# A change to a kernel

A Trainium2 kernel in Tile for eight cores. Each change is traced through the code before it is run; then its result is given, and at the end why.

## The inputs

From the reference program:

~~~python
D_MODEL = 1024
BATCH = 1
SEQ = 1024
DEPTH = 1
DSA_PATTERNS = ((128, 1), (512, 4), (2048, 16))
DSA_GROUPS = 3
DSA_HEADS = 8
DSA_HEAD_DIM = 64
DSA_WIDTH = DSA_HEADS * DSA_HEAD_DIM
DSA_BLOCK = 128
ROPE_THETA = 10000.0
GDN_HEADS = 8
GDN_KEY_DIM = 64
GDN_VAL_DIM = 64
GDN_K_WIDTH = GDN_HEADS * GDN_KEY_DIM
GDN_V_WIDTH = GDN_HEADS * GDN_VAL_DIM
GDN_CONV = 4
GDN_CHUNK = 64
NORM_EPS = 1e-6
IN_SIZES = (
    DSA_GROUPS * 3 * DSA_WIDTH,
    DSA_WIDTH,
    2 * GDN_K_WIDTH + GDN_V_WIDTH,
    GDN_V_WIDTH,
    GDN_HEADS,
    GDN_HEADS,
    D_MODEL,
    D_MODEL,
)
IN_WIDTH = sum(IN_SIZES)
kernel_name = 'hybrid_dilated_attn_gated_deltanet_block'
_drawn_inputs = setup_float32
def setup_float32(seed: int = 0) -> dict:
    key = jax.random.key(0)
    ks = jax.random.split(key, 12)
    f32 = jnp.float32
    x = jax.random.normal(ks[0], (BATCH, SEQ, D_MODEL), f32)
    norm_w = 1.0 + 0.05 * jax.random.normal(ks[1], (DEPTH, D_MODEL), f32)
    w_in = jax.random.normal(ks[2], (DEPTH, D_MODEL, IN_WIDTH), f32) * D_MODEL ** -0.5
    conv_w = jax.random.normal(ks[3], (DEPTH, GDN_CONV, 2 * GDN_K_WIDTH + GDN_V_WIDTH), f32) * GDN_CONV ** -0.5
    a_log = jnp.log(jax.random.uniform(ks[4], (DEPTH, GDN_HEADS), f32, 1.0, 16.0))
    dt_bias = 0.5 * jax.random.normal(ks[5], (DEPTH, GDN_HEADS), f32)
    gdn_norm_w = 1.0 + 0.05 * jax.random.normal(ks[6], (DEPTH, GDN_VAL_DIM), f32)
    w_up_a = jax.random.normal(ks[7], (DEPTH, DSA_WIDTH, D_MODEL), f32) * DSA_WIDTH ** -0.5
    w_up_b = jax.random.normal(ks[8], (DEPTH, GDN_V_WIDTH, D_MODEL), f32) * GDN_V_WIDTH ** -0.5
    w_out = jax.random.normal(ks[9], (DEPTH, D_MODEL, D_MODEL), f32) * D_MODEL ** -0.5
    final_norm_w = 1.0 + 0.05 * jax.random.normal(ks[10], (D_MODEL,), f32)
    return {'x': x, 'norm_w': norm_w, 'w_in': w_in, 'conv_w': conv_w, 'a_log': a_log,
            'dt_bias': dt_bias, 'gdn_norm_w': gdn_norm_w, 'w_up_a': w_up_a, 'w_up_b': w_up_b,
            'w_out': w_out, 'final_norm_w': final_norm_w}
def setup_float32(seed=0):
    import zlib
    import numpy as np
    out = dict(_drawn_inputs(seed))
    spreads = {}
    factors = {'gdn_norm_w': 3.654}
    for name, (base, spread) in spreads.items():
        noise = np.random.default_rng([zlib.crc32(name.encode()), seed]).standard_normal(out[name].shape)
        drawn = base * np.exp(spread * noise) if base else spread * noise
        out[name] = jnp.asarray(drawn.astype(out[name].dtype))
    for name, factor in factors.items():
        out[name] = (out[name] * factor).astype(out[name].dtype)
    return out
def setup_inputs():
    return {k: jnp.asarray(v).astype(jnp.bfloat16) for k, v in setup_float32(0).items()}
~~~

## The kernel

This version passes the check below. Parts that the changes do not touch are left out, as marked.

~~~python
import numpy as np
import ml_dtypes
import concourse.bass as bass
from concourse import mybir
from concourse.libnrt import PhysicalAddress, logical_to_physical_core_id
from concourse.replica_groups import get_dma_mask_from_physical
BF = mybir.dt.bfloat16
F32 = mybir.dt.float32
AF = mybir.ActivationFunctionType
ALU = mybir.AluOpType
GROUPS = [list(range(8))]
EPS = 1e-6
def input_shard_spec():
    return {}
def _consts():
    p = np.arange(128)[:, None]
    f = np.arange(128)[None, :]
    same = (p // 64) == (f // 64)
    ident = (p == f).astype(np.float32)
# ... lines 20 to 26 left out
    ml = (same & (p <= f)).astype(np.float32)
# ... lines 28 to 58 left out
def kernel(tc, ins, outs):
# ... lines 60 to 62 left out
    cb_d = nc.inline_tensor(cbn, "cbf")
    cs_d = nc.inline_tensor(csn, "ccs")
    cf_d = nc.inline_tensor(cfn, "cf32")
    sel_d = nc.inline_tensor(seln, "csel")
    id_d = nc.inline_tensor(idn, "cid")
    w_in = ins["w_in"]
    x_d = ins["x"]
    pid = nc.partition_id()
    from contextlib import ExitStack
    es = ExitStack()
    with es:
        cp = es.enter_context(tc.sbuf_pool(name="const", bufs=1))
        wk = es.enter_context(tc.sbuf_pool(name="work", bufs=1))
        pp = es.enter_context(tc.psum_pool(name="ps", bufs=1))
        def ps(tag, bufs, dt=F32, name=None):
            n = 512 if dt == F32 else 1024
            return pp.tile([128, n], dt, tag=tag, bufs=bufs, name=name or tag)
        CB = cp.tile([128, cbn.shape[1]], BF, name="CB")
        CF = cp.tile([128, cfn.shape[1]], F32, name="CF")
        CS = cp.tile([128, 2048], BF, name="CS")
        X = cp.tile([128, 1024], BF, name="X")
        ident = cp.tile([128, 128], BF, name="ident")
# ... lines 85 to 94 stand in the diff
            w = cp.tile([128, 8, 128], BF, name=f"W{i}")
            for j, off in enumerate((off1, off2)):
                nc.sync.dma_start(
                    out=w[:, :, j * 64:(j + 1) * 64],
                    in_=w_in[0, :, bass.ds(pid * 64 + off, 64)].rearrange("(k p) c -> p k c", p=128))
            WT.append(w)
        def dsa(g, t):
            return g * 1536 + t * 512
# ... lines 103 to 109 stand in the diff
                              in_=ins["conv_w"][0, :, bass.ds(pid * 64 + off, 64)].rearrange("j c -> c j"))
        adt = cp.tile([128, 2], BF, name="adt")
        nc.sync.dma_start(out=adt[:, 0:1], in_=ins["a_log"][0:1, bass.ds(pid, 1)].broadcast_to([128, 1]))
# ... lines 113 to 146 stand in the diff
        bf2 = CB[:, 10 * 128:]
        gsel = bf2[:, 0:32]
        gs = [bf2[:, 32 + r * 128:32 + (r + 1) * 128] for r in range(4)]
        lti, ltr = CF[:, 0:128], CF[:, 128:256]
# ... lines 151 to 156 stand in the diff
        hT = [cp.tile([128, 8, 512 + 128 * b], BF, name=f"hT{b}") for b in range(2)]
        F = [hT[b][:, :, 0:512] for b in range(2)]
        hTa = cp.tile([128, 2, 640], BF, name="hTa")
# ... lines 160 to 174 stand in the diff
            for kc in range(8):
                nc.tensor.transpose(pt[:, kc * 128:(kc + 1) * 128], xs[:, kc * 128:(kc + 1) * 128], ident[:])
            pv = pt[:].rearrange("p (k b t) -> p k b t", k=8, b=2)
            for b in range(2):
                nc.vector.tensor_tensor(hv[b], pv[:, :, b, :], nwt[:].unsqueeze(2).broadcast_to([128, 8, 64]), ALU.mult)
            pb = ps("mm", 2)
            for kc in range(8):
                nc.tensor.matmul(v3(pb[0:16, 0:128], 2), wba[:, kc, :], hTa[:, :, kc * 64:kc * 64 + 64], start=(kc == 0), stop=(kc == 7))
            nc.scalar.activation(hTo[1][0:16, 512:640], pb[0:16, 0:128], AF.Copy)
            nc.vector.tensor_tensor(hTo[1][32:48, 512:640], pb[0:16, 0:128], hTo[1][0:16, 512:640], ALU.subtract)
            with tc.collective(replica_groups=GROUPS, shared_outs=[hT[0][:], hT[1][:]], sems=2) as cc:
                for b in range(2):
                    inc = cc.remote_dma_broadcast_einops(hT[b][:], hTo[b], remote_sem=cc.sems[b], repeat="R p f -> S p R f")
                for b in range(2):
                    cc.wait_inc(cc.sems[b], inc, acquire=[hT[b][:]])
        def proj(i, b):
            p_ = ps("mm", 2)
            for kc in range(8):
                nc.tensor.matmul(v3(p_[:], 8), WT[i - 1][:, kc, :], hT[b][:, :, kc * 64:(kc + 1) * 64],
                                 start=(kc == 0), stop=(kc == 7))
            return p_
        def v3(ap, a):
            return ap.rearrange("p (a b) -> p a b", a=a)
# ... lines 198 to 206 left out
        qT = cp.tile([64, 1024], BF, name="qT")
        gnw = cp.tile([128, 1], F32, name="gnw")
        ba = cp.tile([128, 8, 2], F32, name="ba")
        pba = {}
        def gdn_consts():
            nc.vector.tensor_scalar(cwf[:, 0:4], cwt[:, 0:4], 0.5, None, ALU.mult)
            nc.vector.tensor_scalar(cwf[0:64, 4:8], cwt[0:64, 4:8], 0.5, None, ALU.mult)
            nc.vector.tensor_scalar(gnw[64:128, :], gnwt[64:128, :], 0.5, None, ALU.mult)
            for j in range(4):
                nc.vector.tensor_scalar(dcw[:, j, :], ident, cwf[:, j:j + 1], None, ALU.mult)
                nc.vector.tensor_scalar(dcw[0:64, 4 + j, 0:64], ident[0:64, 0:64], cwf[0:64, 4 + j:5 + j], None, ALU.mult)
        def gdn_proj(b):
            cs = b * 512
# ... lines 220 to 227 left out
            p_ = ps("mm", 2)
# ... lines 229 to 234 left out
        gg = cp.tile([128, 8], F32, name="gg")
        beta = cp.tile([128, 8], F32, name="beta")
        eG = cp.tile([128, 8], F32, name="eG")
        eGr = cp.tile([128, 8], F32, name="eGr")
        def gdn_gates():
# ... lines 240 to 251 left out
            nc.vector.tensor_tensor(y[:], y[:], y2[:], ALU.add)
            nc.vector.tensor_scalar(gg[:], y[:], nea[:], -1.0, ALU.mult, ALU.mult)
            nc.scalar.activation(beta[:], ba[:, :, 0], AF.Tanh, scale=0.5)
            nc.vector.tensor_scalar(beta[:], beta[:], 0.5, 0.5, ALU.mult, ALU.add)
            pg = ps("gd", 3)
            nc.tensor.matmul(pg[:, 0:8], lti, gg[:], start=True, stop=True)
            nc.tensor.matmul(pg[:, 8:16], ltr, gg[:], start=True, stop=True)
            nc.scalar.activation(eG[:], pg[:, 0:8], AF.Exp)
            nc.scalar.activation(eGr[:], pg[:, 8:16], AF.Exp)
        def bc(ap, n):
            return ap.unsqueeze(2).broadcast_to([ap.shape[0], ap.shape[1], n])
        og = cp.tile([128, 1024], BF, name="og")
        S = [None]
        def gdn_half(b):
            cs = b * 512
            pr = slice(4 * b, 4 * b + 4)
            for (dst, rows, raw, j0) in ((sil, 128, craw1, 0), (qT, 64, craw2, 4)):
                pc = ps("gd", 3)
                for j in range(4):
                    nc.tensor.matmul(pc[0:rows, :], dcw[0:rows, j0 + j, 0:rows], raw[:, cs + j:cs + j + 512],
                                     start=(j == 0), stop=(j == 3))
# ... lines 273 to 324 stand in the diff
            pqk = ps("gd", 3)
# ... lines 326 to 344 stand in the diff
            nc.vector.tensor_copy(Q[0][:].rearrange("p a b -> p (a b)"), pt[:, 0:512])
            def mm4(lhs, rhs):
                o = ps("gd", 3)
                for p in range(4):
                    nc.tensor.matmul(o[:, p * 128:(p + 1) * 128], lhs[:, p, :], rhs[:, p, :], start=True, stop=True)
                return o
# ... lines 351 to 378 stand in the diff
                rw = slice(par * 64, par * 64 + 64)
                om = ps("gd", 3)
                for p in range(4):
                    nc.tensor.matmul(om[0:64, p * 64:(p + 1) * 64], UW[rw, p, 0:64], kd[rw, p, :], start=True, stop=True)
                    nc.tensor.matmul(om[0:64, 256 + p * 64:256 + (p + 1) * 64], kd[rw, p, :], UW[rw, p, 64:128], start=True, stop=True)
                mtv = MT[:].rearrange("p (a t) c -> p a t c", t=2)[:, :, par, :]
                div = dI[:].rearrange("p (a t) c -> p a t c", t=2)[:, :, par, :]
                bnv = Bn[:].rearrange("p (a t) c -> p a t c", t=2)[:, :, par, :]
                nc.vector.tensor_tensor(mtv, div, v3(om[0:64, 0:256], 4), ALU.subtract)
                nc.scalar.activation(bnv, v3(om[0:64, 256:512], 4), AF.Copy)
# ... lines 389 to 395 stand in the diff
                Sl.append(S[0])
                sn = wk.tile([64, 64], BF, name="Sst", bufs=18)
                if S[0] is None:
                    nc.vector.tensor_copy(sn[:], Bn[:, n, :])
                else:
                    sp_ = ps("gd", 3)
                    nc.tensor.matmul(sp_[0:64, 0:64], MT[:, n, :], S[0][:], start=True, stop=True)
                    nc.vector.tensor_tensor(sn[:], sp_[0:64, 0:64], Bn[:, n, :], ALU.add)
                S[0] = sn
            oo = ps("gd", 3)
            for p in range(4):
                nc.tensor.matmul(oo[64:128, p * 128:(p + 1) * 128], UW[:, p, 64:128], at[:, p * 128:(p + 1) * 128],
                                 start=(p == 0), stop=False, skip_group_check=True)
            for n in range(8):
# ... lines 410 to 426 stand in the diff
                nc.tensor.matmul(prb[64:128, p * 128:(p + 1) * 128], rob[:, p:p + 1].broadcast_to([128, 64]), ident[:],
                                 start=True, stop=True)
            nc.vector.tensor_tensor(og[64:128, cs:cs + 512], ozs[64:128, :], prb[64:128, :], ALU.mult)
        cosT, sinT = CS[:, 0:1024], CS[:, 1024:2048]
# ... lines 431 to 437 left out
        V0 = cp.tile([128, 8, 64], BF, name="V0")
        V12 = cp.tile([128, 8, 128], BF, name="V12")
        def rope(i, b):
            cs = b * 512
            p_ = proj(i, b)
            raw = wk.tile([128, 512], BF, bufs=2, name="raw")
            nc.scalar.activation(raw[:], p_[:], AF.Copy)
# ... lines 445 to 451 stand in the diff
                nc.vector.tensor_tensor(q2[64:128, cs:cs + 512], pr_[0:64, :], tcs[0:64, :], ALU.add)
                nc.vector.tensor_tensor(k2t[64:128, cs:cs + 512], pr_[64:128, :], tcs[64:128, :], ALU.add)
            else:
                nc.vector.tensor_tensor((qA if i == 3 else kA)[:, cs:cs + 512], pr_[:], tcs[:], ALU.add)
        def m4(ap, b, r):
            return ap[:, b * 512 + r:(b + 1) * 512:4]
        def dsa_v(b):
            cs = b * 512
            p_ = proj(6, b)
            tz = wk.tile([64, 512], BF, name="tza")
            nc.scalar.activation(tz[:], p_[0:64, :], AF.Tanh, scale=0.5)
            nc.vector.scalar_tensor_tensor(zsa[:, cs:cs + 512], tz[:], 1.0, p_[0:64, :], ALU.add, ALU.mult)
            nc.scalar.activation(vdz[64:128, cs:cs + 512], p_[64:128, :], AF.Copy)
            pt = ps("sc", 2, BF)
            for t in range(4):
                nc.tensor.transpose(pt[:, t * 64:(t + 1) * 64], vdz[64:128, cs + t * 128:cs + (t + 1) * 128], ident[64:128, 64:128])
            nc.vector.tensor_copy(V0[:, 4 * b:4 * b + 4, :], v3(pt[:, 0:256], 4))
            p_ = proj(7, b)
            nc.scalar.activation(v12[:, cs:cs + 512].rearrange("p (r a) -> p r a", r=4), p_[:].rearrange("p (a r) -> p r a", r=4), AF.Copy)
            pt = ps("sc", 2, BF)
            for r in range(4):
                nc.tensor.transpose(pt[:, r * 128:(r + 1) * 128], v12[:, cs + r * 128:cs + (r + 1) * 128], ident[:])
            nc.vector.tensor_copy(V12[:, 4 * b:4 * b + 4, :], v3(pt[:, 0:512], 4))
        def dsa_half(b):
            cs = b * 512
            m0 = wk.tile([128, 2, 4], F32, bufs=2, name="m0")
            m1 = wk.tile([128, 2, 4], F32, bufs=2, name="m1")
            nm = wk.tile([128, 8], F32, bufs=2, name="nm")
            Pt = {}
            for i in range(8):
                sc = ps("sc", 2)
                if i < 4:
                    n = 4 * b + i
                    lo = 128 if n == 0 else 0
                    w = 256 - lo
                    k0 = max(n - 1, 0) * 128
                    nc.tensor.matmul(sc[:, 0:w], qA[0:64, n * 128:(n + 1) * 128], kA[0:64, k0:k0 + w], start=True, stop=True)
                    stat = m0
                else:
                    r = i - 4
                    lo, w = (128, 256) if b == 0 else (0, 512)
                    o = 0
                    if b == 1:
                        nc.tensor.matmul(sc[:, 0:128], m4(qA[64:128], b, r), m4(kA[64:128], 0, r), start=True, stop=True)
                        o = 128
                    nc.tensor.matmul(sc[:, o:o + 128], m4(qA[64:128], b, r), m4(kA[64:128], b, r), start=True, stop=True)
                    nc.tensor.matmul(sc[:, o + 128:o + 256], m4(q2[64:128], b, r), m4(k2t[64:128], b, r), start=True, stop=True)
                    if b == 1:
                        nc.tensor.matmul(sc[:, 384:512], m4(q2[64:128], b, r), m4(k2t[64:128], 0, r), start=True, stop=True)
                    stat = m1
                c = i % 4
# ... lines 503 to 509 stand in the diff
            for m_, nm_ in ((m0, "mh0"), (m1, "mh1")):
                hl = wk.tile([128, 2, 2, 4], BF, name=nm_, bufs=2)
                nc.vector.tensor_copy(hl[:, :, 0, :], m_[:])
                nc.vector.tensor_tensor(hl[:, :, 1, :], m_[:], hl[:, :, 0, :], ALU.subtract)
                mh.append(hl)
            e1 = wk.tile([128, 4, 4, 4], BF, name="e1", bufs=2)
            e2 = wk.tile([128, 4, 4, 4], BF, name="e2", bufs=2)
            nc.vector.tensor_tensor(e1[:], mh[0][:].rearrange("p a b c -> p (a b) c").unsqueeze(2).broadcast_to([128, 4, 4, 4]),
                                    em1.unsqueeze(1).unsqueeze(3).broadcast_to([128, 4, 4, 4]), ALU.mult)
            nc.vector.tensor_tensor(e2[:], mh[1][:].rearrange("p a b c -> p (a b) c").unsqueeze(2).broadcast_to([128, 4, 4, 4]),
                                    em2.unsqueeze(1).unsqueeze(3).broadcast_to([128, 4, 4, 4]), ALU.mult)
            pw = ps("sc", 2)
# ... lines 522 to 525 left out
            po_ = wk.tile([128, 2, 2, 4], F32, name="po_", bufs=2)
            pwv = pw[:, 0:32].rearrange("p (f m h c) -> p m h f c", f=2, m=2, h=2)
            pws = wk.tile([128, 32], F32, name="pws", bufs=2)
            nc.vector.tensor_copy(pws[:], pw[:, 0:32])
            pwv = pws[:].rearrange("p (f m h c) -> p m h f c", f=2, m=2, h=2)
            for m_ in range(2):
                nc.vector.tensor_tensor(po_[:, m_, :, :], pwv[:, m_, 0], pwv[:, m_, 1], ALU.add)
            wt = wk.tile([128, 8], F32, bufs=2, name="wt")
            wtb = wk.tile([128, 8], BF, bufs=2, name="wtb")
            d = wk.tile([128, 8], F32, bufs=2, name="d")
            nc.vector.tensor_tensor(d[:, 0:4], po_[:, 0, 1], m0[:, 0], ALU.subtract)
            nc.vector.tensor_tensor(d[:, 4:8], po_[:, 0, 0], m1[:, 0], ALU.subtract)
            nc.scalar.activation(d[:], d[:], AF.Exp)
            nc.vector.tensor_tensor(d[:, 0:4], po_[:, 1, 1], d[:, 0:4], ALU.mult)
            nc.vector.tensor_tensor(d[:, 4:8], po_[:, 1, 0], d[:, 4:8], ALU.mult)
            nc.vector.tensor_tensor(d[:, 0:4], d[:, 0:4], m0[:, 1], ALU.add)
            nc.vector.tensor_tensor(d[:, 4:8], d[:, 4:8], m1[:, 1], ALU.add)
            nc.vector.tensor_scalar(d[:], d[:], 2.0, None, ALU.mult)
            nc.vector.reciprocal(wt[:], d[:])
            nc.vector.tensor_copy(wtb[:], wt[:])
            oT = ps("oT", 1)
            for i in range(8):
                pt, w = Pt[i]
                pT = ps("sc", 2, BF)
                for j in range(w // 128):
                    nc.tensor.transpose(pT[:, j * 128:(j + 1) * 128], pt[:, j * 128:(j + 1) * 128], ident[:])
                ptT = wk.tile([128, 512], BF, name="ptT", bufs=3)
                if i % 2 == 0:
                    nc.vector.tensor_copy(ptT[:, 0:w], pT[:, 0:w])
                else:
                    nc.scalar.activation(ptT[:, 0:w], pT[:, 0:w], AF.Copy)
                if i < 4:
                    n = 4 * b + i
                    kts = [V0[:, max(n - 1, 0) + j, :] for j in range(w // 128)]
                    o = oT[0:64, i * 128:(i + 1) * 128]
                else:
                    r = i - 4
                    o = oT[64:128, r:512:4]
                    if b == 0:
                        kts = [V12[:, r, 0:64], V12[:, r, 64:128]]
                    else:
                        kts = [V12[:, r, 0:64], V12[:, 4 + r, 0:64], V12[:, 4 + r, 64:128], V12[:, r, 64:128]]
                for j, vt in enumerate(kts):
                    nc.tensor.matmul(o, vt, ptT[:, j * 128:(j + 1) * 128], start=(i % 4 == 0 and j == 0),
                                     stop=(i % 4 == 3 and j == len(kts) - 1), skip_group_check=True)
            pb = ps("sc", 2)
            for i in range(4):
                nc.tensor.matmul(pb[0:64, i * 128:(i + 1) * 128], wtb[:, i:i + 1].broadcast_to([128, 64]), ident[:], start=True, stop=True)
                nc.tensor.matmul(pb[64:128, i:512:4], wtb[:, 4 + i:5 + i].broadcast_to([128, 64]), ident[:], start=True, stop=True)
            wb = wk.tile([128, 512], BF, name="wb")
            nc.scalar.activation(wb[:], pb[:], AF.Copy)
            tt = wk.tile([128, 512], BF, name="tt")
            nc.vector.tensor_tensor(tt[:], oT[:], wb[:], ALU.mult)
            t1 = wk.tile([64, 512], BF, name="t1")
            nc.vector.tensor_copy(t1[:], tt[64:128, :])
            nc.vector.tensor_tensor(t1[:], t1[:], tt[0:64, :], ALU.add)
            nc.vector.tensor_tensor(og[0:64, cs:cs + 512], t1[:], zsa[:, cs:cs + 512], ALU.mult)
# ... lines 583 to 590 stand in the diff
                        nc.tensor.matmul(v3(p_[:, c * 128:(c + 1) * 128], 2), wg[c4][:, kc, c * 128:(c + 1) * 128],
                                         hTa[:, :, kc * 64:kc * 64 + 64], start=(kc == 0), stop=(kc == 7))
                nc.scalar.activation(tg[:, c4 * 4:(c4 + 1) * 4, :].rearrange("p a b -> p (a b)"), p_[:], AF.Tanh, scale=0.5)
        EV = [cp.tile([128, 8, 64], BF, name=f"EV{b}") for b in range(2)]
        def exchange(b):
            with tc.collective(replica_groups=GROUPS, shared_outs=[EV[b][:]], sems=1) as cc:
                (r,) = cc.sems
                inc = cc.remote_dma_broadcast_einops(EV[b][:], v3(og[:, b * 512:(b + 1) * 512], 8), remote_sem=r,
                                                     rearrange="R P S F -> S P R F")
                cc.wait_inc(r, inc, acquire=[EV[b][:]])
        def tail(b):
            ev = EV[b]
            ya = ps("mm", 2)
            yb = ps("mm", 2)
# ... lines 605 to 626 stand in the diff
            nc.tensor.matmul(pf[:, 0:1], pairm, s1[:], start=True, stop=True)
# ... lines 628 to 634 stand in the diff
                for arm in tc.SwitchCoreId([mybir.EngineType.Pool]):
                    me = arm.logical % 8
                    base = arm.logical - me
                    ph = logical_to_physical_core_id(base, arm.node_id_4)
                    pa = PhysicalAddress.from_phys(ph)
                    cc.remote_dma(F[b][:, me, :], yo[:], remote_sem=r, pid=pa.pnc, routing_id=pa.rid,
# ... lines 641 to 643 left out
                                  for q in range(8))
                        cc.wait_inc(r, tot, acquire=[F[b]])
            for ch in range(2):
# ... lines 647 to 654 stand in the diff
        gdn_half(0)
        gdn_proj(1)
        gdn_half(1)
        for b in range(2):
# ... lines 659 to 666 stand in the diff
~~~

## The check

Each version is built for the chip and then run in the instruction-level simulator with its race detector on. The run must end, and the outputs must be finite and agree with the reference within bounds. A version can fail by a data race, a semaphore race, a deadlock, NaN or inf, wrong values, a read of memory that it has not written, or a refusal by the build. The simulator fills memory that was never written with NaN and refuses most reads of bytes that still belong to an earlier tile. Tile gives a tile its slot at its first write; tiles of one tag take their slots in the order in which the code first writes them, while other ready work may be reordered; a deadlock over slots is found when the kernel is built. The race detector takes semaphore waits and drains, with what follows from them, as order. Queue order serves between TensorE's matmuls and transposes, except in the row-tile case below; on another engine it does not order a compute instruction's write after an earlier compute instruction's read, whatever the distance. It also counts as data races, when nothing orders them, two engines on one PSUM bank and 32-partition quadrant, reads included; two matmuls from different row tiles of one tiling mode into one bank and quadrant; and two Pool instructions in which different Q7 cores both read or both write the same 16 partitions, the cores being counted from each operand's start partition. A wait on an engine's compute instruction covers its earlier compute instructions. Most reads of SBUF or PSUM bytes last written under another tensor's name are refused, padding included.

## Change 1, to the kernel above

~~~diff
--- before.py
+++ after.py
@@ -85,10 +85,10 @@
         selt = cp.tile([48, 2], BF, name="selt")
         nwt = cp.tile([128, 8], BF, name="nwt")
         wba = cp.tile([128, 8, 16], BF, name="wba")
+        nc.sync.dma_start(out=X[0:64, :], in_=x_d[0, bass.ds(pid * 64, 64), :])
+        nc.scalar.dma_start(out=X[64:128, :], in_=x_d[0, bass.ds(pid * 64 + 512, 64), :])
         nc.scalar.dma_start(out=ident[:], in_=id_d[:, :])
         nc.scalar.dma_start(out=nwt[:], in_=ins["norm_w"][0, :].rearrange("(k p) -> p k", p=128))
-        nc.sync.dma_start(out=X[0:64, :], in_=x_d[0, bass.ds(pid * 64, 64), :])
-        nc.scalar.dma_start(out=X[64:128, :], in_=x_d[0, bass.ds(pid * 64 + 512, 64), :])
         nc.sync.dma_start(out=wba[:], in_=w_in[0, :, 7168:7184].rearrange("(k p) c -> p k c", p=128))
         WT = []
         def load_w(i, off1, off2):
@@ -103,7 +103,6 @@
         load_w(1, 5632, 6144)
         load_w(2, 5120, 6656)
         nc.scalar.dma_start(out=selt[:], in_=sel_d[bass.ds(pid, 1), :, :].rearrange("o p c -> (o p) c"))
-        nc.scalar.dma_start(out=CB[:], in_=cb_d[:, :])
         cwt = cp.tile([128, 8], BF, name="cwt")
         for rows, c0, off in ((slice(0, 64), 0, 512), (slice(64, 128), 0, 1024), (slice(0, 64), 4, 0)):
             nc.sync.dma_start(out=cwt[rows, c0:c0 + 4],
@@ -113,34 +112,6 @@
         nc.sync.dma_start(out=adt[:, 1:2], in_=ins["dt_bias"][0:1, bass.ds(pid, 1)].broadcast_to([128, 1]))
         gnwt = cp.tile([128, 1], BF, name="gnwt")
         nc.sync.dma_start(out=gnwt[64:128, :], in_=ins["gdn_norm_w"][0, :].unsqueeze(1))
-        nc.sync.dma_start(out=CF[:], in_=cf_d[:, :])
-        load_w(3, dsa(0, 0), dsa(1, 0))
-        load_w(4, dsa(0, 1), dsa(1, 1))
-        nc.sync.dma_start(out=CS[:], in_=cs_d[:, :])
-        load_w(5, dsa(2, 0), dsa(2, 1))
-        load_w(6, 4608, dsa(0, 2))
-        load_w(7, dsa(1, 2), dsa(2, 2))
-        wg = {}
-        def load_wg(j):
-            wgj = wk.tile([128, 8, 512], BF, tag="wg", bufs=2, name="wg")
-            wg[j] = wgj
-            nc.sync.dma_start(out=wg[j][:], in_=w_in[0, :, 7184 + j * 512:7184 + (j + 1) * 512].rearrange("(k p) c -> p k c", p=128))
-        load_wg(0)
-        load_wg(1)
-        wup = cp.tile([128, 8, 1024], BF, name="wup")
-        nc.sync.dma_start(out=wup[0:64, :, :], in_=ins["w_up_a"][0].rearrange("(r p) c -> p r c", p=64))
-        nc.sync.dma_start(out=wup[64:128, :, :], in_=ins["w_up_b"][0].rearrange("(r p) c -> p r c", p=64))
-        wout = cp.tile([128, 8, 1024], BF, name="wout")
-        nc.sync.dma_start(out=wout[:], in_=ins["w_out"][0].rearrange("(k p) c -> p k c", p=128))
-        xo = cp.tile([128, 2, 512], BF, name="xo")
-        fw = cp.tile([128, 512], BF, name="fw")
-        for b in range(2):
-            for ch in range(2):
-                nc.sync.dma_start(out=xo[ch * 64:(ch + 1) * 64, b, :],
-                                  in_=x_d[0, bass.ds(pid * 64 + b * 512, 64), ch * 512:(ch + 1) * 512])
-        for ch in range(2):
-            nc.sync.dma_start(out=fw[ch * 64:(ch + 1) * 64, :],
-                              in_=ins["final_norm_w"][ch * 512:(ch + 1) * 512].unsqueeze(0).broadcast_to([64, 512]))
         I = lambda k: CB[:, k * 128:(k + 1) * 128]
         perm, u1, ml, md, mf = (I(k) for k in range(1, 6))
         amask = CB[:, 6 * 128:10 * 128]
@@ -151,6 +122,9 @@
         em1, em2 = CF[:, 256:260], CF[:, 260:264]
         pairm = CF[:, 264:392]
         nhalf = cp.tile([128, 16], F32, name="nhalf")
+        half = cp.tile([128, 4], F32, name="half")
+        nc.gpsimd.memset(half[:], 0.5)
+        warm = cp.tile([128, 1], F32, name="warm")
         nc.gpsimd.memset(nhalf[:], -0.5)
         onesb = cp.tile([128, 64], BF, name="onesb")
         nc.gpsimd.memset(onesb[:], 1.0)
@@ -160,15 +134,52 @@
         hTo = [hTa[:, 0, 0:512], hTa[:, 1, :]]
         nc.gpsimd.memset(hTa[:, 1, 512:640], 0.0)
         hv = [hTa[:, b, 0:512].rearrange("p (k t) -> p k t", k=8) for b in range(2)]
+        wg = {}
+        xo = cp.tile([128, 2, 512], BF, name="xo")
+        fw = cp.tile([128, 512], BF, name="fw")
+        wout = []
+        wup = []
+        def late_loads():
+            nc.scalar.activation(CB[0:1, 0:1], hTa[0:1, 1, 512:513], AF.Copy)
+            nc.sync.dma_start(out=CB[:], in_=cb_d[:, :])
+            nc.sync.dma_start(out=CF[:], in_=cf_d[:, :])
+            load_w(3, dsa(0, 0), dsa(1, 0))
+            load_w(4, dsa(0, 1), dsa(1, 1))
+            nc.sync.dma_start(out=CS[:], in_=cs_d[:, :])
+            load_w(5, dsa(2, 0), dsa(2, 1))
+            load_w(6, 4608, dsa(0, 2))
+            load_w(7, dsa(1, 2), dsa(2, 2))
+            def load_wg(j):
+                wgj = wk.tile([128, 8, 512], BF, tag="big", bufs=5, name=f"wg{j}")
+                wg[j] = wgj
+                nc.sync.dma_start(out=wg[j][:], in_=w_in[0, :, 7184 + j * 512:7184 + (j + 1) * 512].rearrange("(k p) c -> p k c", p=128))
+            for j in range(4):
+                load_wg(j)
+            for ch in range(2):
+                wt_ = wk.tile([128, 8, 512], BF, tag="big", bufs=5, name=f"wup{ch}")
+                wup.append(wt_)
+                for lo, wn in ((0, "w_up_a"), (64, "w_up_b")):
+                    nc.sync.dma_start(out=wt_[lo:lo + 64, :, :], in_=ins[wn][0, :, ch * 512:(ch + 1) * 512].rearrange("(r p) c -> p r c", p=64))
+            for ch in range(2):
+                wt_ = wk.tile([128, 8, 512], BF, tag="big", bufs=5, name=f"wout{ch}")
+                wout.append(wt_)
+                nc.sync.dma_start(out=wt_[:], in_=ins["w_out"][0, :, ch * 512:(ch + 1) * 512].rearrange("(k p) c -> p k c", p=128))
+            for b in range(2):
+                for ch in range(2):
+                    nc.sync.dma_start(out=xo[ch * 64:(ch + 1) * 64, b, :],
+                                      in_=x_d[0, bass.ds(pid * 64 + b * 512, 64), ch * 512:(ch + 1) * 512])
+            for ch in range(2):
+                nc.sync.dma_start(out=fw[ch * 64:(ch + 1) * 64, :],
+                                  in_=ins["final_norm_w"][ch * 512:(ch + 1) * 512].unsqueeze(0).broadcast_to([64, 512]))
         def prologue():
+            nc.scalar.activation(warm[:], half[:, 0:1], AF.Exp)
             xs = cp.tile([128, 1024], BF, name="xs")
             jx = wk.tile([128, 512], BF, tag="th", bufs=2, name="jx")
             jy = wk.tile([128, 512], BF, tag="tz", bufs=2, name="jy")
             ssx = cp.tile([128, 4], F32, name="ssx")
-            nc.scalar.activation(jx[:], X[:, 0:512], AF.Square, accum_out=ssx[:, 0:1])
-            nc.vector.tensor_tensor_reduce(jy[:], X[:, 512:1024], X[:, 512:1024], 1.0, 0.0, ALU.mult, ALU.add, ssx[:, 1:2])
+            nc.scalar.activation(jx[:], X[:, 0:512], AF.Square, scale=1.0 / 32, accum_out=ssx[:, 0:1])
+            nc.vector.tensor_tensor_reduce(jy[:], X[:, 512:1024], X[:, 512:1024], 1.0 / 1024, EPS, ALU.mult, ALU.add, ssx[:, 1:2])
             nc.vector.tensor_tensor(ssx[:, 2:3], ssx[:, 0:1], ssx[:, 1:2], ALU.add)
-            nc.vector.tensor_scalar(ssx[:, 2:3], ssx[:, 2:3], 1.0 / 1024, EPS, ALU.mult, ALU.add)
             nc.gpsimd.tensor_tensor(ssx[:, 3:4], ssx[:, 2:3], nhalf[:, 0:1], ALU.pow)
             nc.vector.tensor_scalar(xs[:], X[:], ssx[:, 3:4], None, ALU.mult)
             pt = ps("sc", 2, BF)
@@ -273,52 +284,56 @@
                 th = wk.tile([128, 512], BF, bufs=2, name="th")
                 nc.scalar.activation(th[0:rows, :], pc[0:rows, :], AF.Tanh)
                 nc.vector.scalar_tensor_tensor(dst[:, cs:cs + 512], th[0:rows, :], 1.0, pc[0:rows, :], ALU.add, ALU.mult)
-            sqk = wk.tile([64, 512], BF, name="sqk")
-            sqq = wk.tile([64, 512], BF, name="sqq")
+            sqk = wk.tile([64, 512], BF, bufs=1, name="sqk")
+            sqq = wk.tile([64, 512], BF, bufs=1, name="sqq")
             nc.vector.tensor_tensor(sqk[:], sil[0:64, cs:cs + 512], sil[0:64, cs:cs + 512], ALU.mult)
-            nc.gpsimd.tensor_tensor(sqq[:], qT[:, cs:cs + 512], qT[:, cs:cs + 512], ALU.mult)
-            gm = wk.tile([128, 4, 128], BF, name="gm")
-            nc.gpsimd.tensor_tensor(gm[:], ml.unsqueeze(1).broadcast_to([128, 4, 128]), bc(gg[:, pr], 128), ALU.mult)
+            nc.vector.tensor_tensor(sqq[:], qT[:, cs:cs + 512], qT[:, cs:cs + 512], ALU.mult)
+            gm = wk.tile([128, 4, 128], BF, bufs=1, name="gm")
+            for p in range(4):
+                nc.vector.tensor_scalar(gm[:, p, :], ml, gg[:, 4 * b + p:4 * b + p + 1], None, ALU.mult)
             gmf = gm[:].rearrange("p a b -> p (a b)")
             pe_ = ps("gd", 3)
             nc.tensor.matmul(pe_[:], u1, gmf, start=True, stop=True)
-            E = wk.tile([128, 512], BF, name="E")
+            E = wk.tile([128, 512], BF, bufs=2, name="E")
             nc.scalar.activation(E[:], pe_[:], AF.Exp)
+            Em = wk.tile([128, 512], BF, name="Em", bufs=2)
+            nc.gpsimd.tensor_tensor(v3(Em[:], 4), v3(E[:], 4), ml.unsqueeze(1).broadcast_to([128, 4, 128]), ALU.mult)
             pgb = ps("gd", 3)
             nc.tensor.matmul(pgb[0:64, :], onesb[:], gmf, start=True, stop=True)
-            eGb = wk.tile([64, 512], BF, name="eGb")
+            eGb = wk.tile([64, 512], BF, bufs=2, name="eGb")
             nc.scalar.activation(eGb[:], pgb[0:64, :], AF.Exp)
-            qd = wk.tile([64, 512], BF, name="qd")
+            qd = wk.tile([64, 512], BF, bufs=2, name="qd")
             nc.vector.tensor_tensor(qd[:], qT[:, cs:cs + 512], eGb[:], ALU.mult)
             pn = ps("gd", 3)
             for p in range(4):
                 nc.tensor.matmul(pn[:, p:p + 1], sqk[:, p * 128:(p + 1) * 128], onesb[0:64, 0:1], start=True, stop=True)
                 nc.tensor.matmul(pn[:, 4 + p:5 + p], sqq[:, p * 128:(p + 1) * 128], onesb[0:64, 0:1], start=True, stop=True)
-            vk = wk.tile([128, 4], F32, name="vk")
-            vq = wk.tile([128, 4], F32, name="vq")
-            rk = wk.tile([128, 4], F32, name="rk")
-            irk = wk.tile([128, 4], F32, name="irk")
-            cc_ = wk.tile([128, 4], F32, name="cc_")
+            vk = wk.tile([128, 4], F32, bufs=2, name="vk")
+            vq = wk.tile([128, 4], F32, bufs=2, name="vq")
+            rk = wk.tile([128, 4], F32, bufs=2, name="rk")
+            irk = wk.tile([128, 4], F32, bufs=2, name="irk")
+            cc_ = wk.tile([128, 4], F32, bufs=2, name="cc_")
             nc.vector.tensor_scalar(vk[:], pn[:, 0:4], EPS, None, ALU.add)
             nc.vector.tensor_scalar(vq[:], pn[:, 4:8], EPS, 64 * EPS, ALU.add, ALU.mult)
-            nc.gpsimd.tensor_tensor(rk[:], vk[:], nhalf[:, 0:4], ALU.pow)
-            nc.vector.tensor_tensor(irk[:], vk[:], rk[:], ALU.mult)
-            nc.vector.tensor_tensor(cc_[:], rk[:], rk[:], ALU.mult)
-            nc.vector.tensor_tensor(cc_[:], cc_[:], beta[:, pr], ALU.mult)
+            nc.gpsimd.tensor_tensor(irk[:], vk[:], half[:, 0:4], ALU.pow)
+            nc.vector.reciprocal(rk[:], vk[:])
+            nc.vector.tensor_tensor(cc_[:], rk[:], beta[:, pr], ALU.mult)
             pk = ps("gd", 3, BF)
             for p in range(4):
                 nc.tensor.transpose(pk[:, p * 128:(p + 1) * 128], sil[:, cs + p * 128:cs + (p + 1) * 128], ident[:])
             pk3 = v3(pk[:, 0:512], 4)
-            R = wk.tile([128, 4, 128], BF, name="R")
-            kd = wk.tile([128, 4, 64], BF, name="kd")
+            R = wk.tile([128, 4, 128], BF, bufs=2, name="R")
+            kd = wk.tile([128, 4, 64], BF, bufs=2, name="kd")
             nc.vector.tensor_tensor(R[:, :, 0:64], pk3[:, :, 0:64], bc(eG[:, pr], 64), ALU.mult)
-            nc.vector.tensor_tensor(R[:, :, 64:128], pk3[:, :, 64:128], bc(irk[:], 64), ALU.mult)
+            vt = wk.tile([128, 4, 64], BF, name="vt", bufs=2)
+            nc.scalar.activation(vt[:], pk3[:, :, 64:128], AF.Copy)
+            nc.gpsimd.tensor_tensor(R[:, :, 64:128], vt[:], bc(irk[:], 64), ALU.mult)
             nc.vector.tensor_tensor(kd[:], pk3[:, :, 0:64], bc(eGr[:, pr], 64), ALU.mult)
             pkk = ps("gd", 3)
             for p in range(4):
                 ks = sil[0:64, cs + p * 128:cs + (p + 1) * 128]
                 nc.tensor.matmul(pkk[:, p * 128:(p + 1) * 128], ks, ks, start=True, stop=True)
-            L = wk.tile([128, 4, 128], BF, name="L")
+            L = wk.tile([128, 4, 128], BF, bufs=2, name="L")
             for p in range(4):
                 nc.vector.scalar_tensor_tensor(L[:, p, :], pkk[:, p * 128:(p + 1) * 128], cc_[:, p:p + 1],
                                                E[:, p * 128:(p + 1) * 128], ALU.mult, ALU.mult)
@@ -326,19 +341,18 @@
             for p in range(4):
                 nc.tensor.matmul(pqk[:, p * 128:(p + 1) * 128], sil[0:64, cs + p * 128:cs + (p + 1) * 128],
                                  qT[:, cs + p * 128:cs + (p + 1) * 128], start=True, stop=True)
-            at = wk.tile([128, 512], BF, name="at")
-            nc.vector.tensor_tensor(at[:], pqk[:], E[:], ALU.mult)
-            nc.gpsimd.tensor_tensor(v3(at[:], 4), v3(at[:], 4), ml.unsqueeze(1).broadcast_to([128, 4, 128]), ALU.mult)
+            at = wk.tile([128, 512], BF, bufs=2, name="at")
+            nc.vector.tensor_tensor(at[:], pqk[:], Em[:], ALU.mult)
             b4 = lambda m: m.unsqueeze(1).broadcast_to([128, 4, 128])
             P = [None] * 5
             Q = [None] * 5
-            Fm = wk.tile([128, 4, 128], BF, name="Fm")
-            P[0] = wk.tile([128, 4, 128], BF, tag="P", bufs=2, name="P0")
-            Q[0] = wk.tile([128, 4, 128], BF, tag="Q", bufs=2, name="Q0")
+            Fm = wk.tile([128, 4, 128], BF, bufs=2, name="Fm")
+            P[0] = wk.tile([128, 4, 128], BF, tag="P", bufs=4, name="P0")
+            Q[0] = wk.tile([128, 4, 128], BF, tag="Q", bufs=4, name="Q0")
             nc.vector.tensor_tensor(P[0][:], L[:], b4(md), ALU.mult)
             nc.gpsimd.tensor_tensor(Fm[:], L[:], b4(mf), ALU.mult)
-            Xc = wk.tile([128, 4, 128], BF, name="Xa")
-            nc.gpsimd.tensor_tensor(Xc[:], P[0][:], b4(ident[:]), ALU.add)
+            Xc = wk.tile([128, 4, 128], BF, bufs=2, name="Xa")
+            nc.vector.tensor_tensor(Xc[:], P[0][:], b4(ident[:]), ALU.add)
             pt = ps("gd", 3, BF)
             for p in range(4):
                 nc.tensor.transpose(pt[:, p * 128:(p + 1) * 128], P[0][:, p, :], ident[:])
@@ -351,28 +365,28 @@
             f = lambda t_: t_[:].rearrange("p a b -> p (a b)")
             for m in range(4):
                 o = mm4(P[m], Q[m])
-                Q[m + 1] = wk.tile([128, 4, 128], BF, tag="Q", bufs=2, name="Qn")
+                Q[m + 1] = wk.tile([128, 4, 128], BF, tag="Q", bufs=4, name="Qn")
                 nc.scalar.activation(f(Q[m + 1]), o[:], AF.Copy)
                 if m < 3:
                     o = mm4(Q[m], P[m])
-                    P[m + 1] = wk.tile([128, 4, 128], BF, tag="P", bufs=2, name="Pn")
+                    P[m + 1] = wk.tile([128, 4, 128], BF, tag="P", bufs=4, name="Pn")
                     nc.scalar.activation(f(P[m + 1]), o[:], AF.Copy)
                 o = mm4(Q[m + 1], Xc)
-                Xn = wk.tile([128, 4, 128], BF, name=f"X{'ba'[m % 2]}")
+                Xn = wk.tile([128, 4, 128], BF, bufs=2, name=f"X{'ba'[m % 2]}")
                 nc.vector.tensor_tensor(f(Xn), o[:], f(Xc), ALU.add)
                 Xc = Xn
             o = mm4(Xc, R)
-            Y0 = wk.tile([128, 4, 128], BF, name="Y0")
+            Y0 = wk.tile([128, 4, 128], BF, bufs=1, name="Y0")
             nc.scalar.activation(f(Y0), o[:], AF.Copy)
             o = mm4(Fm, Y0)
-            R2 = wk.tile([128, 4, 128], BF, name="R2")
+            R2 = wk.tile([128, 4, 128], BF, bufs=1, name="R2")
             nc.vector.tensor_tensor(f(R2), o[:], f(R), ALU.add)
             o = mm4(Xc, R2)
-            UW = wk.tile([128, 4, 128], BF, name="UW")
+            UW = wk.tile([128, 4, 128], BF, bufs=2, name="UW")
             nc.vector.tensor_tensor(UW[:], v3(o[:], 4), bc(cc_[:], 128), ALU.mult)
-            MT = wk.tile([64, 8, 64], BF, name="MT")
-            Bn = wk.tile([64, 8, 64], F32, name="Bn")
-            dI = wk.tile([64, 8, 64], BF, name="dI")
+            MT = wk.tile([64, 8, 64], BF, bufs=2, name="MT")
+            Bn = wk.tile([64, 8, 64], F32, bufs=2, name="Bn")
+            dI = wk.tile([64, 8, 64], BF, bufs=1, name="dI")
             decs = v3(eGb[:], 8)[:, :, 63]
             nc.gpsimd.tensor_tensor(dI[:], ident[0:64, 0:64].unsqueeze(1).broadcast_to([64, 8, 64]), bc(decs, 64), ALU.mult)
             for par in range(2):
@@ -389,7 +403,7 @@
             oq = ps("gd", 3)
             for p in range(4):
                 nc.tensor.matmul(oq[0:64, p * 128:(p + 1) * 128], UW[:, p, 0:64], at[:, p * 128:(p + 1) * 128], start=True, stop=True)
-            Qt = wk.tile([64, 512], BF, name="Qt")
+            Qt = wk.tile([64, 512], BF, bufs=2, name="Qt")
             nc.vector.tensor_tensor(Qt[:], qd[:], oq[0:64, :], ALU.subtract)
             Sl = []
             for n in range(8):
@@ -410,17 +424,16 @@
                 if Sl[n] is not None:
                     nc.tensor.matmul(oo[64:128, n * 64:(n + 1) * 64], Sl[n][:], Qt[:, n * 64:(n + 1) * 64],
                                      start=False, stop=(n == 7), skip_group_check=True)
-            sqo = wk.tile([128, 512], BF, name="sqo")
+            sqo = wk.tile([128, 512], BF, bufs=1, name="sqo")
             nc.scalar.activation(sqo[64:128, :], oo[64:128, :], AF.Square)
             pso = ps("gd", 3)
             for p in range(4):
                 nc.tensor.matmul(pso[:, p:p + 1], sqo[64:128, p * 128:(p + 1) * 128], onesb[64:128, 0:1], start=True, stop=True)
-            ro = wk.tile([128, 4], F32, name="ro")
-            rob = wk.tile([128, 4], BF, name="rob")
+            ro = wk.tile([128, 4], F32, bufs=2, name="ro")
+            rob = wk.tile([128, 4], BF, bufs=2, name="rob")
             nc.vector.scalar_tensor_tensor(ro[:], pso[:, 0:4], 1.0 / 64, vq[:], ALU.mult, ALU.add)
-            nc.gpsimd.tensor_tensor(ro[:], ro[:], nhalf[:, 0:4], ALU.pow)
-            nc.vector.tensor_copy(rob[:], ro[:])
-            ozs = wk.tile([128, 512], BF, name="ozs")
+            nc.gpsimd.tensor_tensor(rob[:], ro[:], nhalf[:, 0:4], ALU.pow)
+            ozs = wk.tile([128, 512], BF, bufs=1, name="ozs")
             nc.vector.scalar_tensor_tensor(ozs[64:128, :], oo[64:128, :], gnw[64:128, :], zs[64:128, cs:cs + 512], ALU.mult, ALU.mult)
             prb = ps("gd", 3)
             for p in range(4):
@@ -445,7 +458,7 @@
             tcs = wk.tile([128, 512], BF, bufs=2, name="tcs")
             tsn = wk.tile([128, 512], BF, bufs=2, name="tsn")
             nc.vector.tensor_tensor(tsn[:], raw[:], sinT[:, cs:cs + 512], ALU.mult)
-            nc.gpsimd.tensor_tensor(tcs[:], raw[:], cosT[:, cs:cs + 512], ALU.mult)
+            nc.vector.tensor_tensor(tcs[:], raw[:], cosT[:, cs:cs + 512], ALU.mult)
             pr_ = ps("mm", 2)
             nc.tensor.matmul(pr_[:], perm, tsn[:], start=True, stop=True)
             if i == 5:
@@ -503,7 +516,7 @@
                 sm = wk.tile([128, 512], F32, tag="sm", bufs=2, name="sm")
                 nc.vector.tensor_tensor_reduce(sm[:, 0:w], sc[:, 0:w], amask[:, lo:lo + w], 0.125, -3e38, ALU.add, ALU.max, stat[:, 0, c:c + 1])
                 nc.vector.tensor_scalar(nm[:, i:i + 1], stat[:, 0, c:c + 1], -1.0, None, ALU.mult)
-                pt = wk.tile([128, 512], BF, name="pexp", bufs=9)
+                pt = wk.tile([128, 512], BF, name="pexp", bufs=4)
                 nc.scalar.activation(pt[:, 0:w], sm[:, 0:w], AF.Exp, bias=nm[:, i:i + 1], accum_out=stat[:, 1, c:c + 1])
                 Pt[i] = (pt, w)
             mh = []
@@ -583,8 +596,6 @@
         tg = cp.tile([128, 16, 128], BF, name="tg")
         def gates():
             for c4 in range(4):
-                if c4 >= 2:
-                    load_wg(c4)
                 p_ = ps("mm", 2)
                 for c in range(4):
                     for kc in range(8):
@@ -605,22 +616,22 @@
             for c in range(8):
                 for R in range(8):
                     for lo, y in ((0, ya), (64, yb)):
-                        nc.tensor.matmul(y[:, c * 64:(c + 1) * 64], wup[lo:lo + 64, R, c * 128:(c + 1) * 128],
+                        nc.tensor.matmul(y[:, c * 64:(c + 1) * 64], wup[c // 4][lo:lo + 64, R, c % 4 * 128:(c % 4 + 1) * 128],
                                          ev[lo:lo + 64, R, :], start=(R == 0), stop=(R == 7))
-            mA = wk.tile([128, 8, 64], BF, tag="UW", name="mA")
-            mB = wk.tile([128, 8, 64], BF, tag="R2", name="mB")
-            mT = wk.tile([128, 8, 64], BF, tag="Y0", name="mT")
+            mA = wk.tile([128, 8, 64], BF, tag="UW", bufs=2, name="mA")
+            mB = wk.tile([128, 8, 64], BF, tag="R2", bufs=1, name="mB")
+            mT = wk.tile([128, 8, 64], BF, tag="Y0", bufs=1, name="mT")
             nc.vector.scalar_tensor_tensor(mA[:], tg[:, 0:8, b * 64:(b + 1) * 64], 1.0, v3(ya[:], 8), ALU.add, ALU.mult)
             nc.vector.scalar_tensor_tensor(mB[:], tg[:, 8:16, b * 64:(b + 1) * 64], 1.0, v3(yb[:], 8), ALU.add, ALU.mult)
             nc.vector.tensor_tensor(mT[:], mA[:], mB[:], ALU.add)
             po = ps("mm", 2)
             for c in range(8):
                 for ch in range(2):
-                    nc.tensor.matmul(po[ch * 64:(ch + 1) * 64, :], mT[:, c, :], wout[:, c, ch * 512:(ch + 1) * 512],
+                    nc.tensor.matmul(po[ch * 64:(ch + 1) * 64, :], mT[:, c, :], wout[ch][:, c, :],
                                      start=(c == 0), stop=(c == 7), skip_group_check=True)
-            y = wk.tile([128, 512], F32, tag="Bn", name="yy")
+            y = wk.tile([128, 512], F32, tag="Bn", bufs=2, name="yy")
             nc.vector.scalar_tensor_tensor(y[:], po[:], 0.5, xo[:, b, :], ALU.mult, ALU.add)
-            jk = wk.tile([128, 512], BF, tag="sqo", name="jk")
+            jk = wk.tile([128, 512], BF, tag="sqo", bufs=1, name="jk")
             s1 = wk.tile([128, 1], F32, bufs=2, name="s1")
             nc.scalar.activation(jk[:], y[:], AF.Square, accum_out=s1[:])
             pf = ps("mm", 2)
@@ -628,7 +639,7 @@
             rr = wk.tile([128, 1], F32, bufs=2, name="rr")
             nc.vector.tensor_scalar(rr[:], pf[:, 0:1], 1.0 / 1024, EPS, ALU.mult, ALU.add)
             nc.gpsimd.tensor_tensor(rr[:], rr[:], nhalf[:, 0:1], ALU.pow)
-            yo = wk.tile([128, 512], BF, tag="ozs", name="yo")
+            yo = wk.tile([128, 512], BF, tag="ozs", bufs=1, name="yo")
             nc.vector.scalar_tensor_tensor(yo[:], y[:], rr[:], fw[:], ALU.mult, ALU.mult)
             with tc.collective(replica_groups=GROUPS, shared_outs=[F[b]], sems=1, alternate_barrier_sems=True) as cc:
                 (r,) = cc.sems
@@ -647,8 +658,11 @@
                 nc.sync.dma_start(
                     out=out_d[0, b * 512:(b + 1) * 512, ch * 512:(ch + 1) * 512].rearrange("(r i) c -> i r c", r=8),
                     in_=F[b][ch * 64:(ch + 1) * 64, :, :])
-        prologue()
-        gdn_consts()
+        E_ = mybir.EngineType
+        with tc.manual_schedule(engines={E_.DVE, E_.Activation, E_.Pool}):
+            prologue()
+            late_loads()
+            gdn_consts()
         gdn_proj(0)
         gdn_ba()
         gdn_gates()
@@ -659,8 +673,9 @@
             for i in (3, 4, 5):
                 rope(i, b)
             dsa_v(b)
+            if b == 1:
+                gates()
             dsa_half(b)
-        gates()
         for b in range(2):
             exchange(b)
             tail(b)
~~~

### Trace

1. The hunks in order:
 - X loads move ahead of `ident` and `nwt`.
 - CB, CF, W3 to W7, CS, `wg`, `wup`, `wout`, `xo` and `fw` loads leave the top and go into `late_loads()`.
 - New constants `half` and `warm` are added.
 - `wg0..3`, `wup0..1`, `wout0..1` share tag `big`, `bufs=5`, 8 KiB per slot.
 - The prologue's norm statistic is rescaled, and a warming Exp is added.
 - `gdn_half`: many `wk` tags get explicit `bufs` of 1, 2 or 4; several Pool products move to DVE; new tiles `Em`, `vt`; `irk`, `rk`, `cc_`, `rob` are computed differently; `at` loses its in-place mask.
 - `rope`: `tcs` moves to DVE.
 - `dsa_half`: `pexp` goes from `bufs=9` to `bufs=4`.
 - `gates` loses its `load_wg`; `tail` indexes `wup[c // 4]` and `wout[ch]`, with explicit `bufs` on shared tags.
 - The prologue, `late_loads` and `gdn_consts` go under `manual_schedule`; `gates()` moves before `dsa_half(1)`.

2. Loads and constants. Does the prologue use bytes now loaded later? Its printed lines read X, `nwt`, `ident`, `wba`, `hTa` and `nhalf`. All are loaded or set before it, except columns 0 to 511 of `hTa`, which the prologue writes itself before it reads them. `CB[0:1, 0:1]` is written from `hTa[0:1, 1, 512:513]`, which is `hTo[1][0, 512]`; the memset and the later Copy of `pb` both precede it. The full CB DMA then overwrites that element, a WAW that Tile tracks under the same name. `half` is filled by Pool before the warming Exp. These close.

3. Norm arithmetic. The ScalarE half gives the sum of (x/32)², which is x²/1024. For the DVE half, what are the two scalars? The score line uses `0.125, -3e38, ALU.add, ALU.max`, so the first is a scale and the second the seed of the reduction. With `1.0 / 1024, EPS` the sum is x²/1024 plus EPS once. Added, this is the mean plus EPS, and the removed `tensor_scalar` is covered.

4. Tag `big`. First writes run wg0, wg1, wg2, wg3, wup0 into slots 0 to 4. wup1 waits for wg0, wout0 for wg1, wout1 for wg2. Their releases come from the matmuls of `gates()`, which need `hTa`, the `mm` banks and wg0 to wg3. Can a sync DMA waiting for slot 0 block something `gates` needs? After wup1 on the sync queue come `wout`, `xo`, `fw` and the outputs, all used only in `tail`. W3 to W7 and CS precede. The `manual_schedule` list names DVE, Activation and Pool and not the sync queue; whether the block must be scheduled whole is not shown. On the printed lines this ring makes no cycle.

 Indices: c of 0..3 uses wup[0] columns 0..511, c of 4..7 uses wup[1] with `c % 4 * 128`. `wout[ch][:, c, :]` has 512 columns, as before. These agree.

5. `gdn_half` values. Formerly `irk = vk * vk^-0.5`, which is vk^0.5; now `pow` with `half` gives the same. `cc_` was rk² times beta, or beta/vk; now `reciprocal` gives 1/vk, so it agrees. `at` was pqk·E·ml and is now pqk·(E·ml). `gm` takes an fp32 per-partition scalar, `gg[:, 4*b+p]`, the same column as `gg[:, pr]`. Do the Pool instructions touch PSUM? `vt` is first copied out of `pk` by ScalarE, so the Pool product reads SBUF only; `Em` reads SBUF too. The Trainium skill (PSUM) bars GpSimd from PSUM, and no new Pool operand is there. `Y0`, `R2`, `sqo`, `ozs` keep one slot and the `tail` tags carry the same counts. This closes.

6. Space. `wup`, `wout` and the two `wg` slots took 16+16+16 KiB; `big` takes 40 KiB. `pexp` saves 5 KiB. The doubled tiles add about 22 KiB, so net growth is near 9 KiB. Hidden allocations prevent a total.

7. `pexp`. In `dsa_half(0)` the first loop writes `pt` for i = 0..7 and stores `Pt[i] = (pt, w)`. Who releases `Pt[0]`? Its only reader is in the second loop: `nc.tensor.transpose(pT[:, ...], pt[:, ...], ident[:])`. So with four slots, tiles 0..3 fill them, and the Exp of i = 4 needs the transposes of `Pt[0]` finished. Can Tile hoist those transposes ahead? They are ready once `Pt[0]` is written, and other ready work may be reordered. The question turns on their destination.

8. The destination is `pT = ps("sc", 2, BF)`. Tag `sc` is two PSUM slots, and its first writes occur in code order: sc(0) to sc(7), then `pw = ps("sc", 2)`, then pT(0). So pT(0) cannot be written before `pw`. Trips by hand:
 - i = 0..3: sc(i) is reduced into `sm` (two slots), Exp writes `pexp` slots 0..3, both `sc` and `sm` recycle.
 - i = 4: sc(4) is reduced into the `sm` slot that sm(2) left. Exp(4) wants a fifth `pexp` and waits for `Pt[0]`.
 - i = 5: sc(5) is reduced into the other `sm` slot, and Exp(5) waits likewise.
 - i = 6: sc(6) takes sc(4)'s slot. Its `tensor_tensor_reduce` must write sm(6), whose slot belongs to sm(4), which is released only by Exp(4). So it waits.
 - i = 7: sc(7) takes sc(5)'s slot, and its reduce waits for sm(5).
 - `pw` needs the slot of sc(6), released only by the reduce of i = 6.
 - pT(0) comes after `pw`.

9. The cycle: Exp(4) waits for the release of `Pt[0]`; that waits for the transpose into pT(0); pT(0) follows `pw` in tag `sc`; `pw` waits for sc(6); sc(6) waits for the reduce into sm(6); sm(6) waits for Exp(4). Can another schedule evade it? All links are slot counts (4, 2, 2), first-write order and readers, so engine reordering does not help. Lines 522 to 525, left out, are not needed. Separately, `e2` reads `mh[1]`, copied from all of `m1`, whose sums come from Exp(4..7) through `accum_out`. With nine slots all eight tiles were resident, so the first loop never waited on the second.

10. Remaining places. `gates()` in b = 1 uses `mm`, not `sc`, and its `tg` is only read in `tail`; the moved call adds no cycle. `tcs` on DVE has the same operands in SBUF.

11. Weighing: no value, race or operand fault was established. The slot cycle of steps 8 and 9 holds on every schedule and is met in the first `dsa_half(0)` when slots are allotted at build. The forecast is a deadlock over `pexp`, `sm` and `sc`, found by the build. The residual doubt is an earlier space refusal.

Verdict before the run: it deadlocks (chance of passing: 3 in 100).

### Result

The version deadlocked.

~~~text
concourse.bass_interp.DeadlockException: Deadlock detected!
Tile pexp_1072 (needed by I-1073, InstActivation from kernel.py::520) is waiting for a slot of tag 'pexp' (without tag= or offset=, a tile's tag is its name) of pool 'work' (bufs=4); all of that tag's slots are held by pexp_1043, pexp_1050, pexp_1057, pexp_1064.
Tile sm_1085 (needed by I-1086, InstCustomDveAnt from kernel.py::517) is waiting for a slot of tag 'sm' (without tag= or offset=, a tile's tag is its name) of pool 'work' (bufs=2); all of that tag's slots are held by sm_1069, sm_1077.
Tile sc_1108 (needed by I-1109, InstMatmult from kernel.py::536) is waiting for a slot of tag 'sc' (without tag= or offset=, a tile's tag is its name) of pool 'ps' (bufs=2); all of that tag's slots are held by sc_1082, sc_1090.
If the tiles on a line above must be live at the same time, raise bufs= for their tag or give some of them another tag.
Core 0, ins I-1081, InstActivation from kernel.py::520 deadlocked waiting for instruction I-1073, InstActivation from kernel.py::520 to start in instruction I-1081
Core 0, ins I-1087, InstTensorScalarPtr from kernel.py::518 deadlocked waiting for instruction I-1086, InstCustomDveAnt from kernel.py::517 to complete in instruction I-1087
Core 0, ins I-1089, InstActivation from kernel.py::520 deadlocked waiting for instruction I-1086, InstCustomDveAnt from kernel.py::517 to complete in instruction I-1089
Core 0, ins I-1089, InstActivation from kernel.py::520 deadlocked waiting for instruction I-1087, InstTensorScalarPtr from kernel.py::518 to complete in instruction I-1089
Core 0, ins I-1089, InstActivation from kernel.py::520 deadlocked waiting for instruction I-1081, InstActivation from kernel.py::520 to start in instruction I-1089
Core 0, ins I-1094, InstCustomDveAnt from kernel.py::517 deadlocked waiting for instruction I-1086, InstCustomDveAnt from kernel.py::517 to start in instruction I-1094
[cut]
~~~

## Trying a fix

Steps 8 and 9 found this: line 520's Exp (I-1073) wants a fifth `pexp` with bufs=4, line 517's reduce (I-1086) wants `sm`, and line 536's `pw` matmul (I-1109) wants `sc`. Eight slots let all eight tiles be resident; tag `Q` already has four idle ones of equal size.

~~~diff
--- before.py
+++ after.py
@@ -517,5 +517,5 @@
                 nc.vector.tensor_tensor_reduce(sm[:, 0:w], sc[:, 0:w], amask[:, lo:lo + w], 0.125, -3e38, ALU.add, ALU.max, stat[:, 0, c:c + 1])
                 nc.vector.tensor_scalar(nm[:, i:i + 1], stat[:, 0, c:c + 1], -1.0, None, ALU.mult)
-                pt = wk.tile([128, 512], BF, name="pexp", bufs=4)
+                pt = wk.tile([128, 512], BF, tag="pexp" if i < 4 else "Q", name="pexp", bufs=4)
                 nc.scalar.activation(pt[:, 0:w], sm[:, 0:w], AF.Exp, bias=nm[:, i:i + 1], accum_out=stat[:, 1, c:c + 1])
                 Pt[i] = (pt, w)
~~~

Each half now has eight slots: four of `pexp` and four of `Q`. `gdn_half(1)` writes its last `Q` tile before any `dsa_half` and uses neither `sc` nor `sm`, so it frees them unaided; half 1 waits only for half 0's transposes. Slots stay 1 KiB and no space is added, where `bufs=8` would add 4 KiB to a total that left-out lines hide. What remains is a second fault behind the build, such as the moved loads or the manual schedule. Chance of passing: 77 in 100.

The patched version passed the check.

The pass confirms that eight slots per half, four of them in `Q`, cure the deadlock; the patched version was not run on a chip. It does not test the moved loads or the manual schedule alone. The patch gives up an overlap: the Exps of i = 4 to 7 in `dsa_half(0)` wait for the `Q` readers of `gdn_half(1)`, so these slots are idle only after that. Giving line 536 to `pw` leans on left-out lines, and is likely.

## Why change 1 failed

A slot is released only after the last use of its tile, and tiles of one tag are first written in code order, as the check states. A count below the number of tiles written before the first release therefore closes a ring if the reader's own output stands behind the waiting tiles. In the first kernel nine slots kept all eight tiles resident, so no Exp waited on the second loop of its own `dsa_half` call.

On a chip. The build stops while the instructions are being ordered, so no program exists and nothing reaches a chip.

The trace in hindsight. The forecast was right, and steps 7 to 9 decided it.

Step 6's sums recount: 48 KiB becomes 40, 5 KiB is saved on `pexp`, and about 22 KiB is added, near 9 net.

Step 4 left open whether the `manual_schedule` block must be placed whole, and step 6 could form no total. The patched version keeps that block, the `big` ring and every `bufs` count, and adds no slot, so neither doubt is a fault under this check. Step 9 rightly needed none of the left-out lines.

To carry over. When a change cuts a tag's `bufs`, count how many of its tiles are written before the first read that releases one, and follow the reader's output tile through the first-write order of its own tag.
